# A change to a kernel

A Trainium2 kernel in raw Bass. Each change is traced through the code before it is run; then its result is given, and at the end why.

## The inputs

From the reference program:

~~~python
D_MODEL = 1024
BATCH = 1
SEQ = 256
DEPTH = 2
BLOCK = 128
HEAD_DIM = 64
N_HEADS_FOX = 16
N_HEADS_DIL = 16
WIDTH_FOX = N_HEADS_FOX * HEAD_DIM
WIDTH_DIL = N_HEADS_DIL * HEAD_DIM
DIL_PATTERNS = ((128, 1), (512, 4), (2048, 16))
N_HEADS_RET = 4
RET_QK_DIM = 256
RET_V_DIM = 512
RET_CHUNK = 128
ROT_BASE = 10000.0
EPS = 1e-6
NEG = -1e30
N_EVEN = (DEPTH + 1) // 2
N_ODD = DEPTH // 2
EVEN_IN = 4 * WIDTH_FOX + N_HEADS_FOX + 4 * WIDTH_DIL
EVEN_MIX = WIDTH_FOX + WIDTH_DIL
ODD_IN = 2 * N_HEADS_RET * RET_QK_DIM + 2 * N_HEADS_RET * RET_V_DIM
ODD_MIX = N_HEADS_RET * RET_V_DIM
f32 = jnp.float32
N_HEADS = 8
N_KV = 2
HPG = N_HEADS // N_KV
ATTN_W = N_HEADS * HEAD_DIM
KV_W = N_KV * HEAD_DIM
CONV_CH = D_MODEL - ATTN_W
CONV_W = 3
D_MIX = ATTN_W + CONV_CH
CMP_BLOCK = 32
CMP_STRIDE = 16
CMP_HIDDEN = 256
SEL_BLOCK = 64
SEL_TOPN = 16
WINDOW = 512
WIN_QBLOCK = 128
SEL_QCHUNK = 64
D_FF = 2816
N_EXPERTS = 8
TOP_K = 2
D_FF_EXPERT = 1408
N_DENSE = (DEPTH + 1) // 2
def setup_inputs(seed=0):
    out = dict(first_inputs(seed))
    for name, value in second_inputs(seed + 1).items():
        if name != "x":
            out[name + "_2"] = value
    return out
def setup_inputs(seed=0):
    import zlib
    import numpy as np
    out = dict(_drawn_inputs(seed))
    spreads = {}
    factors = {'even_norm': 4.29, 'cmp_pos_2': 4.638, 'cmp_b1_2': 8.0, 'cmp_b2_2': 8.0, 'odd_norm': 8.0}
    for name, (base, spread) in spreads.items():
        noise = np.random.default_rng([zlib.crc32(name.encode()), seed]).standard_normal(out[name].shape)
        drawn = base * np.exp(spread * noise) if base else spread * noise
        out[name] = jnp.asarray(drawn.astype(out[name].dtype))
    for name, factor in factors.items():
        out[name] = (out[name] * factor).astype(out[name].dtype)
    return out
~~~

## The kernel

This version passes the check below. Parts that the changes do not touch are left out, as marked.

~~~python
from contextlib import ExitStack
import numpy as np
import concourse.bass as bass
from concourse import mybir
P = 128
S = 256
NT = S // P
D = 1024
KD = D // P
SLOT = 2048
RING = 3
HD = 64
# ... lines 13 to 19 left out
FT = 22
NE = 8
PAIRS = NE // 2
NSMALL = 16 + 2 * 24 + NE
NEG = -1e30
SCALE = HD ** -0.5
ALPHA = (2 * DEPTH) ** 0.25
EPS, LN_EPS = 1e-6, 1e-5
F32 = mybir.dt.float32
F32R = mybir.dt.float32r
ALU = mybir.AluOpType
ACT = mybir.ActivationFunctionType
AX = mybir.AxisListType
EV_V, EV_G = (8, 20), (24, 28)
EV_OUT = 32
OD_QK, OD_V, OD_G, OD_OUT = 40, 48, 56, 64
L_IN = (72, 124)
I_KC, I_U, I_W1, I_C, I_B = 4, 5, 7, 11, 13
L_WO = (87, 139)
# ... lines 39 to 44 stand in the diff
C_ROW = C_CMP + 2 * NCMP
C_RANK = C_ROW + 2
C_IOTA = C_RANK + NE
N_CONST = C_IOTA + P
E_DIL = 0
E_CUM = E_DIL + 384
O_RET = 0
O_COS = O_RET + RH * 384
O_SIN = O_COS + S
N_EXTRA = O_SIN + S
V_EVEN, V_ODD = 0, 8
V_LN = 16
V_BF = V_LN + 4 * 16
V_POS = V_BF + 16
V_B1 = V_POS + 64
V_B2K = V_B1 + 8
V_B2V = V_B2K + 2
V_CONV = V_B2V + 128
N_VEC = V_CONV + 24
def shape_constants():
# ... lines 65 to 73 left out
    count = sum(((dist >= 0) & (dist % r == 0) & (dist <= w)).astype(np.float64)
                for w, r in ((128, 1), (512, 4), (2048, 16)))
    even[:, E_DIL:E_DIL + 384] = np.where(count > 0, np.log(np.maximum(count, 1)) / SCALE, NEG)
# ... lines 77 to 88 left out
    inv = (1.0 / (10000.0 ** np.linspace(0.0, 1.0, P))).astype(np.float32)
    ang = inv[:, None] * np.arange(S, dtype=np.float32)[None, :]
    odd[:, O_COS:O_COS + S] = np.cos(ang.astype(np.float64))
    odd[:, O_SIN:O_SIN + S] = np.sin(ang.astype(np.float64))
    c[:, C_RANK:C_RANK + NE] = NE - np.arange(NE)
    c[:, C_IOTA:C_IOTA + P] = np.arange(P)
    return c, np.stack([even, odd])
class Ticks:
    def __init__(self, eng, sem):
        self.eng, self.sem, self.n = eng, sem, 0
    def __call__(self, ins):
        ins.then_inc(self.sem, 1)
        self.n += 1
    def sync(self):
        self.eng.wait_ge(self.sem, self.n)
def build(nc, a, out):
    ctx = ExitStack()
    with ctx:
        def sb(name, shape, dt=F32):
# ... lines 108 to 114 stand in the diff
        y_at = nc.sbuf_base
        y_hi, y_lo = sb("y_hi", [P, FT, S], F32R), sb("y_lo", [P, FT, S], F32R)
        y_spare = [nc.alloc_sbuf_tensor_at(f"y_spare{j}", [P, FT, S], F32, offset=y_at + 4 * FT * S * j) for j in range(2)]
        x = sb("x", [P, NT, D])
        const = sb("const", [P, N_CONST])
        vec = sb("vec", [P, N_VEC])
        small_hi, small_lo = sb("small_hi", [P, KD, NSMALL], F32R), sb("small_lo", [P, KD, NSMALL], F32R)
        arena = sb("arena", [P, 8192])
        prob = sb("prob", [P, 2 * AHEAD, 384])
        over = sb("over", [P, 2, NT, P])
        probT = sb("probT", [P, 2, 384])
        stat = sb("stat", [P, 2 * AHEAD, 6])
        tiny = sb("tiny", [P, 256])
        part = sb("part", [P, 2, 512])
        extra = sb("extra", [P, N_EXTRA])
        def view(at, shape):
            n = int(np.prod(shape))
            names = " ".join("abc"[:len(shape)])
            return arena[:, at:at + n].rearrange(f"p ({names}) -> p {names}", **dict(zip("abc", shape)))
# ... lines 134 to 151 left out
        xc_hi, xc_lo = (t[:, 8:12, :].rearrange("p a b -> p (a b)")[:, 0:960]
                        .rearrange("p (a b c) -> p a b c", a=2, b=16) for t in (y_hi, y_lo))
        hid = extra[:, 0:120].rearrange("p (a b c) -> p a b c", a=2, b=2)
        kc2 = extra[:, 120:150]
        hid_rows = extra[0:2 * NCMP, 512:1024]
        vc2 = extra[0:NCMP, 160:288].rearrange("p (a b) -> p a b", a=2)
        gates = extra[:, 288:336].rearrange("p (a b) -> p a b", a=NT)
        c8 = part[:, 0, 0:S]
        g_ps = [ctx.enter_context(nc.psum_tensor(f"g_ps{j}", [P, 512], F32)) for j in range(3)]
        a_ps = [ctx.enter_context(nc.psum_tensor(f"a_ps{j}", [P, 512], F32)) for j in range(4)]
        o_ps = ctx.enter_context(nc.psum_tensor("o_ps", [P, 512], F32))
        zero_col = sb("zero_col", [P, 1])
        logits = extra[0:NE, 512:512 + S]
        f_acc = view(0, (NT, D))
        o_sb = view(2048, (2, D))
        upto = view(6144, (NT, S))
        sel = view(6656, (NT, 2, P))
        sel_g = view(7168, (NT, 2, P))
# ... lines 170 to 176 stand in the diff
        oyT = view(0, (16, S))
# ... lines 178 to 184 stand in the diff
        const_in, vec_in, small_in, x_in = sem("const_in"), sem("vec_in"), sem("small_in"), sem("x_in")
        extra_in, rows_in, w2_in, final_in = sem("extra_in"), sem("rows_in"), sem("w2_in"), sem("final_in")
        small_hi_done, small_done = sem("small_hi_done"), sem("small_done")
        act_own, dve_own, pool_own = sem("act_own"), sem("dve_own"), sem("pool_own")
        n_z, root_in, root_done = sem("n_z"), sem("root_in"), sem("root_done")
        n_tr, n_ev, n_hi, n_lo, h_done = sem("n_tr"), sem("n_ev"), sem("n_hi"), sem("n_lo"), sem("h_done")
        narrow_full = sem("narrow_full")
        f_in, f_exp, f_ln, f_log, f_cum, f_c8 = (sem("f_" + n) for n in ("in", "exp", "ln", "log", "cum", "c8"))
        sc_full, mx_done, ex_done, over_done = (sem(n) for n in ("sc_full", "mx_done", "ex_done", "over_done"))
        tr_done, pv_done, o_free = (sem(n) for n in ("tr_done", "pv_done", "o_free"))
        pt_done = [sem("pt_even"), sem("pt_odd")]
        gate_done, y_made, y_split = sem("gate_done"), sem("y_made"), sem("y_split")
        r_sc, r_dec, r_out, r_norm, r_tr, r_hi, r_lo = (
            sem("r_" + n) for n in ("sc", "dec", "out", "norm", "tr", "hi", "lo"))
        r_y, r_ev = sem("r_y"), sem("r_ev")
        z_pad, xc_made, xc_hi_done, xc_split = sem("z_pad"), sem("xc_made"), sem("xc_hi_done"), sem("xc_split")
        hid_copied, hid_turned, kv_full, kc_done, gates_done = (
            sem(n) for n in ("hid_copied", "hid_turned", "kv_full", "kc_done", "gates_done"))
        m_logits, m_copied = sem("m_logits"), sem("m_copied")
        m_d, m_exp, m_on, m_rank, upto_in, m_loops = (sem("m_" + n) for n in ("d", "exp", "on", "rank", "upto_in", "loops"))
        m_now, m_sel, m_x, m_xhi, m_xlo = (sem("m_" + n) for n in ("now", "sel", "x", "xhi", "xlo"))
        m_tr, m_back, m_ytr, m_yhi, m_y, m_osb, m_sct, m_acc = (
            sem("m_" + n) for n in ("tr", "back", "ytr", "yhi", "y", "osb", "sct", "acc"))
        out_done = sem("out_done")
        g_slots = [s for a0, n in ([(0, 32), (40, 24), (91, 22)]
                                   + [(L_IN[l] + c, n) for l in range(DEPTH) for c, n in ((0, 7), (I_W1, 1), (I_W1 + 3, 1), (I_C, 4))]
                                   + [(MOE + 33 * i, 22) for i in range(PAIRS)]) for s in range(a0, a0 + n)]
        g_nth = {s: sum(1 for r in g_slots if r < s and r % 3 == s % 3) for s in g_slots}
        A_L = (16, 28)
        Y_L, Y_FFN = (8, 8 + 6 + FT), 8 + 6
# ... lines 215 to 241 left out
                                         first=br in (0, 2), last=br in (1, 2),
                                         k_ready=(kc_done, l + 1) if c else None,
                                         v_ready=(g_free[j], nth + 1) if c else None))
            return jobs
        def spans(jb):
            return ((0, NCMP), (NCMP, NCMP)) if jb["mask"] == "cmp" else ((0, P), (P, S))
        pair_g = [sum(1 for m in range(FT) if (MOE + m) % 3 == j) for j in range(3)]
        def loops_of(eng):
            eng.wait_ge(m_loops, 1)
            return eng.value_load(loops[0:1, 0:1], min_val=PAIRS - 1, max_val=2 * PAIRS - 1)
        T_BANK = (o_ps, a_ps[3])
        G_AFTER = ((0,), (1,), (2, 3), (4,))
        L_STEPS = {0: (4,), 1: (5,), 2: (6,), 3: (7, 8), 4: (9, 10), 5: (11,), 6: (12,), 8: (13,), 9: (14,)}
        STEP_ROWS, STEP_TURN, STEP_KV = 4, 5, 6
        GATHER = (1, 3, 5, 7)
        block = ctx.enter_context(nc.Block())
        from_x, from_y = (x_hi, x_lo), (y_hi, y_lo)
        @block.sync
        def _(sp):
# ... lines 261 to 280 stand in the diff
        @block.gpsimd
        def _(pool):
            own = Ticks(pool, pool_own)
            pool.dma_start(small_raw, a["small"]).then_inc(small_in, 16)
            pool.dma_start(extra[:, :], a["extra"][0]).then_inc(extra_in, 16)
            own(pool.memset(zero_col[:, :], 0.0))
            own(pool.memset(tiny[:, 226:228], -0.5))
            own.sync()
            pool.memset(c8, 0.0).then_inc(z_pad, 1)
            roots = []
            def root():
                roots.append(0)
                pool.wait_ge(root_in, len(roots))
                pool.tensor_tensor(tiny[:, 228:230], tiny[:, 224:226], tiny[:, 226:228], ALU.pow).then_inc(root_done, 1)
            def split_x(i):
                for b in range(4):
                    pool.wait_ge(n_hi, 4 * i + b + 1)
                    pool.tensor_tensor(x_lo[:, 2 * b:2 * b + 2, :], xT[:, 2 * b:2 * b + 2, :],
                                       x_hi[:, 2 * b:2 * b + 2, :].bitcast(F32), ALU.subtract).then_inc(n_lo, 1)
            def split_y(made, count, src, at, n, turn=0):
                pool.wait_ge(made, count)
                own(pool.tensor_tensor(y_hi[:, at:at + n, :], src,
                                       zero_col[:, 0:1].unsqueeze(2).to_broadcast([P, n, S]), ALU.add))
                pool.wait_ge(pool_own, own.n + FT * turn)
# ... lines 305 to 310 left out
            def token_h(i, tiles=range(NT)):
# ... lines 312 to 316 left out
                for t in tiles:
                    ins = pool.tensor_tensor(x[:, t, :], x[:, t, :], row[:, 1, :], ALU.add)
# ... lines 319 to 343 left out
            for l in range(DEPTH):
# ... lines 345 to 363 left out
                if l == 0:
                    for m in range(FT):
# ... lines 366 to 378 left out
        def _(pe):
# ... lines 380 to 390 left out
            def weights(s, shape):
                kw = dict(zip("kc", shape))
                return pick((w_hi[s % RING], w_lo[s % RING]), lambda t: t[:, :].rearrange("p (k c) -> p k c", **kw))
            coming = []
            def rows_slot(s):
                pe.wait_ge(lo_done, s + 1)
# ... lines 397 to 413 left out
            def token_slot(s):
                pe.wait_ge(lo_done, s + 1)
# ... lines 416 to 418 left out
            def out_slot(s0, halves, n):
                s, c, h = s0 + n, n % 4, n // 4
                pe.wait_ge(lo_done, s + 1)
# ... lines 422 to 445 left out
            def attention(jobs, a0, outs_read, between):
                def scores(i, jb):
# ... lines 448 to 452 left out
                    for t, (at, keys) in enumerate(spans(jb)):
                        for h in range(2):
                            mm = mm32(a_ps[h][:, at:at + keys], jb["q"][h][:, t * P:(t + 1) * P],
                                      jb["k"][h][:, 0:keys], stop=jb["fox"] is None)
                        if jb["fox"] is not None:
# ... lines 458 to 463 left out
                def turn(i, jb):
# ... lines 465 to 493 left out
                for i in range(len(jobs) + 3):
                    if i < len(jobs):
                        scores(i, jobs[i])
                    if 2 <= i < len(jobs) + 2:
                        turn(i - 2, jobs[i - 2])
# ... lines 499 to 591 left out
            def feed_forward(s0):
                for m in range(FT):
                    rows_slot(s0 + m)
                for c in range(FT // 2):
                    s = s0 + FT + c
                    pe.wait_ge(lo_done, s + 1)
                    pe.wait_ge(y_split, Y_FFN + 2 * c + 2)
                    w = weights(s, (2, D))
                    for k in range(2):
                        for t in range(NT):
                            for n in range(2):
                                mm = parts_mm(a_ps[2 * t + n][:, :],
                                              pick(from_y, lambda u: u[:, 2 * c + k, t * P:(t + 1) * P]),
                                              pick(w, lambda u: u[:, k, n * 512:(n + 1) * 512]), c == 0 and k == 0,
                                              c == FT // 2 - 1 and k == 1)
                    mm.then_inc(used, 1)
            transposed_norm(2)
            for l in range(DEPTH):
# ... lines 610 to 616 left out
                def compress(kind, h):
# ... lines 618 to 621 left out
                    pe.wait_ge(lo_done, s + 1)
# ... lines 623 to 699 left out
            def experts(i, last):
# ... lines 701 to 705 left out
                def turn_hidden(c):
                    if c == 0:
                        pe.wait_ge(m_acc, 1 + 4 * i)
                    if c >= 2:
                        pe.wait_ge(m_y, c - 1 + FT // 2 * i)
                    for m in (2 * c, 2 * c + 1):
                        j = (MOE + m) % 3
                        pe.wait_ge(g_free[j], g_nth[MOE + m] + 1 + pair_g[j] * i)
                        tr = turned(a_ps[2 + c % 2][:, (m % 2) * P:(m % 2 + 1) * P], hidden_at(m))
                    tr.then_inc(m_ytr, 1)
                for m in range(FT):
                    s, e = MOE + m, m // 11
                    pe.wait_ge(lo_done, s + 1 + 33 * i)
# ... lines 719 to 726 left out
                for c in range(FT // 2):
                    s = MOE + FT + c
                    pe.wait_ge(lo_done, s + 1 + 33 * i)
                    pe.wait_ge(m_y, c + 1 + FT // 2 * i)
# ... lines 731 to 737 left out
                    if c == 0:
                        turn_hidden(FT // 2 - 1)
# ... lines 740 to 744 left out
                        else:
                            pe.wait_ge(m_xlo, 4 + q + 4 * i)
                        gather(q, o_ps)
                pe.wait_ge(m_back, 1 + i)
                pe.wait_ge(m_osb, 4 + 4 * i)
                for t in range(NT):
                    for n in range(2):
                        for e in range(2):
                            mm = mm32(a_ps[2 * t + n][:, :], back[:, e, t * P:(t + 1) * P],
                                      o_sb[:, e, n * 512:(n + 1) * 512], e == 0, e == 1)
                mm.then_inc(m_sct, 1)
            before = loops_of(pe)
            with pe.Fori(0, before) as i:
                experts(i, False)
            experts(before, True)
        @block.scalar
        def _(act):
            own = Ticks(act, act_own)
# ... lines 763 to 774 stand in the diff
                act.activation(dst, src, ACT.Copy).then_inc(g_free[s % 3], 1)
                ahead(s)
            def hi_x(i):
                for b in range(4):
                    act.wait_ge(n_ev, 4 * i + b + 1)
                    act.activation(x_hi[:, 2 * b:2 * b + 2, :], xT[:, 2 * b:2 * b + 2, :], ACT.Copy).then_inc(n_hi, 1)
            def attention(jobs, a0, between):
                def exps(i, h):
                    n, slot = 2 * (a0 + i) + h, 2 * ((a0 + i) % AHEAD) + h
                    act.wait_ge(mx_done, n + 1)
                    for t, (at, keys) in enumerate(spans(jobs[i])):
                        pr = prob[:, slot, at:at + keys]
                        ins = act.activation(pr, pr, ACT.Exp, bias=stat[:, slot, t:t + 1], scale=-1.0,
                                             accum_out=stat[:, slot, 2 + t:3 + t])
                    ins.then_inc(ex_done, 1)
                def copy_odd(i):
                    m = a0 + i
                    act.wait_ge(tr_done, 2 * m + 2)
                    if m >= 1:
                        act.wait_ge(pv_done, m)
                    p, w = (NCMP, S) if jobs[i]["mask"] == "cmp" else (P, 384)
                    act.activation(probT[0:p, 1, 0:w], a_ps[3][0:p, 0:w], ACT.Copy).then_inc(pt_done[1], 1)
# ... lines 797 to 805 left out
            split_hi(0, 0, 0)
            hi_x(0)
            for s in (1, 2):
                split_hi(s, 0, s)
            act.wait_ge(small_in, 16)
            act.activation(small_hi[:, :, :], small_raw, ACT.Copy).then_inc(small_hi_done, 1)
            act.wait_ge(n_lo, 4)
            def even_slot(s):
# ... lines 814 to 818 left out
                elif m < 8:
                    ins = act.activation(qkv[b][m // 4][:, 2 * (m % 4):2 * (m % 4) + 2, :], src, ACT.Copy)
                else:
                    for t in range(NT):
                        ins = act.activation(qkv[b][2][t][:, (m - 8) * S:(m - 7) * S], src[:, t, :], ACT.Copy)
                ins.then_inc(g_free[s % 3], 1)
                ahead(s)
# ... lines 826 to 837 left out
            for b in (0, 64):
                ins = act.activation(c8[b:b + HF, :], a_ps[1][0:HF, 0:S], ACT.Copy, scale=-1.0 / SCALE)
# ... lines 840 to 844 left out
            attention(pairs_even(1), 8, lambda i: even_slot(24 + i) if i < 8 else ahead(EV_OUT + i - 8))
            for n in range(3, 8):
                ahead(EV_OUT + n)
            hi_x(1)
            act.wait_ge(n_lo, 8)
            for s in range(OD_QK, OD_QK + 8):
                ahead(s)
            for m in range(8):
                copy_slot(OD_V + m, rv[:, :, m * S:(m + 1) * S])
            def gate_slot(u):
# ... lines 855 to 859 left out
                ahead(s)
# ... lines 861 to 863 left out
            def copy_turned(b):
                act.wait_ge(r_tr, b + 1)
                act.activation(oyT[:, 2 * b:2 * b + 2, :], T_BANK[b % 2][:, :].rearrange("p (a b) -> p a b", a=2),
                               ACT.Copy).then_inc(r_ev, 1)
# ... lines 868 to 871 left out
            for n in range(8):
                ahead(OD_OUT + n)
# ... lines 874 to 876 left out
            for l in range(DEPTH):
# ... lines 878 to 889 left out
                for g in range(NKV):
                    for d in range(2):
                        ins = act.activation(skd[64 * d:64 * d + 64, :, g, :],
                                             g_ps[s % 3][64 * g:64 * g + 64, :].rearrange("p (a b) -> p a b", a=2),
                                             ACT.Copy)
                ins.then_inc(g_free[s % 3], 1)
                ahead(s)
                copy_slot(s0 + 3, sv[:, :, :, :].rearrange("p t b d -> p t (b d)"))
                def between(i):
                    first = s0 + I_W1
                    for m in L_STEPS.get(i, ()):
                        if m == I_U:
                            act.wait_ge(xc_made, l + 1)
                            act.activation(xc_hi, xc, ACT.Copy).then_inc(xc_hi_done, 1)
                        if m in (I_U, I_U + 1):
                            copy_slot(s0 + m, cu[:, 2 * (m - I_U):2 * (m - I_U) + 2, :])
                        else:
                            ahead(s0 + m)
                    if i == STEP_ROWS:
                        act.wait_ge(used, first + 4)
                        act.activation(hid_rows, g_ps[first % 3][0:2 * NCMP, :], ACT.Copy).then_inc(hid_copied, 1)
# ... lines 911 to 920 left out
                for s in range(L_WO[l], L_WO[l] + 4):
                    ahead(s)
# ... lines 923 to 926 left out
                if l == 0:
                    for m in range(FT):
                        hidden(FFN_IN + m, FFN_IN + m)
                        ahead(FFN_IN + m)
                    for s in range(FFN_DOWN, FFN_DOWN + 11):
                        ahead(s)
                else:
                    act.wait_ge(m_d, 1)
                    act.activation(tiny[:, 100:102], tiny[:, 98:100], ACT.Exp).then_inc(m_exp, 1)
                    def next_x(q, count, bank=o_ps):
                        act.wait_ge(m_x, count)
                        act.activation(x_hi[:, 2 * q:2 * q + 2, :], bank[:, :].rearrange("p (a b) -> p a b", a=2),
                                       ACT.Copy).then_inc(m_xhi, 1)
                    before = loops_of(act)
                    for q in range(4):
                        next_x(q, q + 1, a_ps[q])
                    def experts(i, last):
                        act.wait_ge(m_tr, 1 + i)
                        act.activation(back[:, :, :], o_ps[:, :].rearrange("p (a b) -> p a b", a=2), ACT.Copy).then_inc(m_back, 1)
                        def y_high(c):
                            act.wait_ge(m_ytr, c + 1 + FT // 2 * i)
                            act.activation(y_hi[:, 2 * c:2 * c + 2, 0:P],
                                           a_ps[2 + c % 2][:, 0:S].rearrange("p (a b) -> p a b", a=2), ACT.Copy).then_inc(m_yhi, 1)
                        for m in range(FT):
                            s = MOE + m
                            if m % 2 == 0 and m >= 4:
# ... lines 953 to 959 stand in the diff
                            if c in (6, 10):
                                e = c // 10
# ... lines 962 to 968 stand in the diff
                    with act.Fori(0, before) as i:
                        experts(i, False)
                    experts(before, True)
        @block.vector
        def _(dve):
            own = Ticks(dve, dve_own)
            def split_lo(s, turn, slot):
                if s >= N_SLOTS:
                    return
# ... lines 978 to 987 stand in the diff
                    own.sync()
            roots = []
            def inverse_root():
                a_, y, t = (tiny[:, c:c + 2] for c in (224, 228, 230))
                roots.append(0)
                dve.wait_ge(root_done, len(roots))
                chain(lambda: dve.tensor_tensor(t, y, y, ALU.mult),
                      lambda: dve.tensor_tensor(t, t, a_, ALU.mult),
                      lambda: dve.tensor_scalar(t, t, -0.5, 1.5, ALU.mult, ALU.add),
                      lambda: dve.tensor_tensor(y, y, t, ALU.mult))
                return y
            def rms():
                for t in range(NT):
                    own(dve.tensor_tensor_reduce(z[:, t, :], x[:, t, :], x[:, t, :], 1.0, 0.0, ALU.mult, ALU.add,
                                                 tiny[:, 192 + t:193 + t]))
                own.sync()
                dve.tensor_scalar(tiny[:, 224:226], tiny[:, 192:194], 1.0 / D, EPS, ALU.mult, ALU.add).then_inc(root_in, 1)
                return inverse_root()
            def moments(src, eps):
# ... lines 1007 to 1015 left out
                dve.tensor_scalar(tiny[:, 224:226], var, eps, None, ALU.add).then_inc(root_in, 1)
# ... lines 1017 to 1022 left out
            def gain_rows(i, gain, bias):
                for b in range(4):
                    dve.wait_ge(n_tr, 4 * i + b + 1)
                    for j in range(2):
                        k = 2 * b + j
                        ins = dve.tensor_scalar(xT[:, k, :], a_ps[b][:, j * S:(j + 1) * S], vec[:, gain + k:gain + k + 1],
                                                None if bias is None else vec[:, bias + k:bias + k + 1],
                                                ALU.mult, *(() if bias is None else (ALU.add,)))
                    ins.then_inc(n_ev, 1)
                while later:
                    ahead(later.pop())
            later = []
            def add_residual(s0, halves, scale, between=None):
                for n in range(4 * halves):
                    if n >= 4 * (halves - 1):
# ... lines 1038 to 1040 left out
                        own(dve.scalar_tensor_tensor(xs, xs, scale, a_ps[c][:, :].rearrange("p (a b) -> p a b", a=2),
                                                     ALU.mult, ALU.add))
                    if n == 4 * halves - 1:
                        later.append(s0 + n)
                    else:
                        ahead(s0 + n)
# ... lines 1047 to 1049 left out
            def router():
# ... lines 1051 to 1068 left out
                best(on1, mx[0])
                chain(lambda: dve.scalar_tensor_tensor(lg, on1, NEG, lg, ALU.mult, ALU.add))
                best(on2, mx[1])
                dve.tensor_tensor(tiny[:, 98:100], mx[1], mx[0], ALU.subtract).then_inc(m_d, 1)
                dve.tensor_tensor(lg, on1, on2, ALU.add).then_inc(m_on, 1)
                dve.wait_ge(m_exp, 1)
                w1_, w2_, den = tiny[:, 102:104], tiny[:, 104:106], tiny[:, 106:108]
                chain(lambda: dve.tensor_scalar(den, tiny[:, 100:102], 1.0, None, ALU.add),
                      lambda: dve.reciprocal(w1_, den),
                      lambda: dve.tensor_tensor(w2_, w1_, tiny[:, 100:102], ALU.mult),
                      lambda: dve.tensor_tensor(on1, on1, wide(w1_), ALU.mult),
                      lambda: dve.tensor_tensor(on2, on2, wide(w2_), ALU.mult))
                for half in range(2):
                    own(dve.tensor_tensor(ranks[:, 1, :, half * NE:(half + 1) * NE], on1, on2, ALU.add))
                dve.wait_ge(h_done, 4)
                dve.memset(f_acc[:, :, :], 0.0).then_inc(m_acc, 1)
                dve.wait_ge(m_rank, 1)
                most = tiny[0:1, 110:111]
                chain(lambda: dve.tensor_tensor(gate, a_ps[1][:, 0:32].rearrange("p (a b) -> p a b", a=2)[:, :, 0:NE], lg, ALU.mult),
# ... lines 1088 to 1094 stand in the diff
                dve.wait_ge(m_now, 1 + count)
                iota = const[:, C_IOTA:C_IOTA + P]
                for t in range(NT):
                    for e in range(2):
                        r, g = (ranks_now[:, c, t, e:e + 1] for c in range(2))
                        dve.tensor_scalar(sel[:, t, e, :], iota, r, None, ALU.is_equal).then_inc(m_sel, 1)
                        dve.tensor_scalar(sel_g[:, t, e, :], iota, r, g, ALU.is_equal, ALU.mult).then_inc(m_sel, 1)
            def attention(jobs, a0, group_out, between):
                def largest(i, jb):
                    dve.wait_ge(sc_full, a0 + i + 1)
                    table = {"causal": const[:, C_CAUSAL:C_CAUSAL + 384], "dil": extra[:, E_DIL:E_DIL + 384],
                             "cmp": const[:, C_CMP:C_CMP + 2 * NCMP]}[jb["mask"]]
                    for h in range(2):
                        n, slot = a0 + i, 2 * ((a0 + i) % AHEAD) + h
                        if n >= AHEAD:
                            dve.wait_ge(tr_done, 2 * (n - AHEAD + 1))
                        for t, (at, keys) in enumerate(spans(jb)):
                            ins = dve.tensor_tensor_reduce(prob[:, slot, at:at + keys], a_ps[h][:, at:at + keys],
                                                           table[:, at:at + keys], -SCALE, 3e38, ALU.add, ALU.min,
                                                           stat[:, slot, t:t + 1])
                        ins.then_inc(mx_done, 1)
                def inverse_sums(i, jb):
# ... lines 1117 to 1121 left out
                    if jb["gate"] is not None:
# ... lines 1123 to 1157 left out
            for s in range(RING):
                split_lo(s, 0, s)
            dve.wait_ge(small_hi_done, 1)
            dve.tensor_tensor(small_lo[:, :, :], small_raw, small_hi[:, :, :].bitcast(F32), ALU.subtract).then_inc(small_done, 1)
            for s in range(4):
                ahead(s)
            f, u_, ab, e_, l_, lf = (tiny[:, c:c + 32] for c in (0, 32, 64, 96, 128, 160))
            dve.wait_ge(narrow_full, 1)
            for t in range(NT):
                own(dve.tensor_tensor(f[:, HF * t:HF * t + HF], a_ps[0][:, 32 * t:32 * t + HF], vec[:, V_BF:V_BF + HF], ALU.add))
# ... lines 1168 to 1172 left out
            dve.tensor_scalar(e_, e_, 1.0, None, ALU.add).then_inc(f_ln, 1)
# ... lines 1174 to 1176 left out
            for s in range(4, 12):
                ahead(s)
# ... lines 1179 to 1186 left out
            def with_gates(i):
                if i < 8:
                    if i < 4:
                        even_y(i, oT)
                    ahead(EV_G[0] + i)
                else:
                    ahead(EV_OUT + i - 8)
                    if i > 8:
                        even_y(i - 5, oT2)
            attention(pairs_even(0), 0, outputs_to(oT), lambda i: ahead(12 + i) if i < 11 else None)
            ahead(23)
# ... lines 1198 to 1202 left out
            ahead(EV_OUT + 3)
# ... lines 1204 to 1211 left out
            for s in range(OD_QK, OD_QK + 8):
# ... lines 1213 to 1222 left out
                own(dve.tensor_tensor(dst[:, 1, :], ss[:, 0, :], cc[:, 1, :], ALU.add))
                own.sync()
                ahead(s)
            for s in range(OD_V, OD_V + 8):
                ahead(s)
# ... lines 1228 to 1241 left out
            for h in range(RH):
                decayed(h)
                for u in G_AFTER[h]:
                    ahead(OD_G + u)
# ... lines 1246 to 1255 left out
            for u in range(5, 8):
                ahead(OD_G + u)
# ... lines 1258 to 1270 left out
            for l in range(DEPTH):
# ... lines 1272 to 1277 left out
                for s in range(s0, s0 + 4):
                    ahead(s)
# ... lines 1280 to 1283 left out
                def blocks(s, ps):
                    dve.wait_ge(used, s + 1)
                    for kind in range(2):
                        pos = V_POS + 32 * l + 16 * kind
                        for g in range(NKV):
                            for par in range(2):
                                for half in range(2):
                                    src = ps[64 * g:64 * g + 64, kind, :].rearrange(
                                        "p (n r two) -> p r n two", two=2, r=8)[:, :, half:half + NCMP, par]
                                    to = slice(64 * par, 64 * par + 64)
                                    ins = dve.tensor_tensor(
                                        xc[to, kind, 8 * half:8 * half + 8, g * NCMP:(g + 1) * NCMP], src,
                                        vec[to, pos + 8 * half:pos + 8 * half + 8].unsqueeze(2)
                                        .to_broadcast([64, 8, NCMP]), ALU.add)
# ... lines 1298 to 1308 left out
                def convolved(s, ps, k):
# ... lines 1310 to 1312 left out
                    for tap in range(3):
                        for q in range(2):
# ... lines 1315 to 1318 left out
                            else:
                                own(dve.scalar_tensor_tensor(yp[:, q, :], src, w, yp[:, q, :], ALU.mult, ALU.add))
# ... lines 1321 to 1323 left out
                def between(i):
                    if i == STEP_KV:
                        j, _ = kv_turn(l)
                        dve.wait_ge(kv_full, l + 1)
                        dve.tensor_scalar(kc2[:, :], g_ps[j][:, 0:30], vec[:, V_B2K + l:V_B2K + l + 1], None,
                                          ALU.add).then_inc(kc_done, 1)
                        dve.tensor_tensor(vc2[:, :, :], g_ps[j][0:NCMP, 128:256].rearrange("p (a b) -> p a b", a=2),
                                          vec[0:NCMP, V_B2V + 64 * l:V_B2V + 64 * (l + 1)].unsqueeze(1)
                                          .to_broadcast([NCMP, 2, HD]), ALU.add).then_inc(g_free[j], 1)
                    for m in L_STEPS.get(i, ()):
# ... lines 1334 to 1341 left out
                        ahead(s)
                def outputs(g):
                    if g < 4:
                        dve.tensor_copy(soT[:, g, :], o_ps[:, 0:S]).then_inc(o_free, 1)
                    else:
# ... lines 1347 to 1349 left out
                        dve.tensor_tensor(part[:, g % 2, 0:S], o_ps[:, 0:S], soT[:, g, :], ALU.add).then_inc(y_made, 1)
# ... lines 1351 to 1355 left out
                def hidden(s, u0, m, count):
                    j, yp = s % 3, part[:, m % 2, 0:S]
                    dve.wait_ge(gate_done, count)
                    dve.wait_ge(y_split, u0 - 1)
                    dve.tensor_tensor(yp, gate_view(s)[:, 0:S], g_ps[j][:, S:2 * S], ALU.mult).then_inc(g_free[j], 1)
                if l == 0:
                    for m in range(FT):
                        hidden(FFN_IN + m, Y_FFN + m, m, m + 1)
                        ahead(FFN_IN + m)
                    dve.wait_ge(h_done, 2)
                    for s in range(FFN_DOWN, FFN_DOWN + 10):
                        ahead(s)
                    later.append(FFN_DOWN + 10)
                    dve.wait_ge(used, FFN_DOWN + 11)
                    for t in range(NT):
                        for n in range(2):
                            xs = x[:, t, n * 512:(n + 1) * 512]
                            own(dve.scalar_tensor_tensor(xs, xs, ALPHA, a_ps[2 * t + n][:, :], ALU.mult, ALU.add))
# ... lines 1374 to 1377 left out
                before = loops_of(dve)
                def next_x(q, count, bank=o_ps):
                    dve.wait_ge(m_xhi, count)
                    dve.tensor_tensor(x_lo[:, 2 * q:2 * q + 2, :], bank[:, :].rearrange("p (a b) -> p a b", a=2),
                                      x_hi[:, 2 * q:2 * q + 2, :].bitcast(F32), ALU.subtract).then_inc(m_xlo, 1)
                for q in range(4):
                    next_x(q, q + 1, a_ps[q])
                def experts(i, last):
                    def y_low(c):
                        dve.wait_ge(m_yhi, c + 1 + FT // 2 * i)
                        dve.tensor_tensor(y_lo[:, 2 * c:2 * c + 2, 0:P],
                                          a_ps[2 + c % 2][:, 0:S].rearrange("p (a b) -> p a b", a=2),
                                          y_hi[:, 2 * c:2 * c + 2, 0:P].bitcast(F32), ALU.subtract).then_inc(m_y, 1)
                    for m in range(FT):
                        s = MOE + m
                        if m % 2 == 0 and m >= 4:
                            y_low((m - 4) // 2)
                        dve.wait_ge(gate_done, FT + m + 1 + FT * i)
                        if m >= 8:
# ... lines 1397 to 1403 stand in the diff
                    for c in range(11):
                        if c < 2:
                            y_low(9 + c)
                        if c in (6, 10):
                            e = c // 10
# ... lines 1409 to 1415 stand in the diff
                    dve.wait_ge(m_sct, 1 + i)
                    dve.wait_ge(m_acc, 1 + 4 * i)
                    for t in range(NT):
                        for n in range(2):
                            fa = f_acc[:, t, n * 512:(n + 1) * 512]
                            dve.tensor_tensor(fa, fa, a_ps[2 * t + n][:, :], ALU.add).then_inc(m_acc, 1)
                with dve.Fori(0, before) as i:
                    experts(i, False)
                experts(before, True)
                dve.wait_ge(m_acc, 5 + 4 * before)
                for t in range(NT):
                    own(dve.scalar_tensor_tensor(x[:, t, :], x[:, t, :], ALPHA, f_acc[:, t, :], ALU.mult, ALU.add))
                own.sync()
            layer_norm()
            dve.wait_ge(rows_in, 80)
            dve.wait_ge(n_z, 14)
            own(dve.tensor_tensor(x[:, 1, :], z[:, 1, :], row[:, 0, :], ALU.mult))
            own.sync()
            dve.tensor_tensor(x[:, 1, :], x[:, 1, :], row[:, 1, :], ALU.add).then_inc(h_done, 1)
def in_slots(w):
    n = w.shape[1] // S
    return w.reshape(KD, P, n, S).transpose(2, 1, 0, 3).reshape(n, P, SLOT)
def out_slots_of(w):
    h = w.shape[0] // D
    return w.reshape(h, KD, P, 4, S).transpose(0, 3, 2, 1, 4).reshape(4 * h, P, SLOT)
def ffn_slots(wg, wu, wd):
    gu = np.stack([wg.reshape(KD, P, FT, P), wu.reshape(KD, P, FT, P)], 3)
    return np.concatenate([gu.transpose(2, 1, 0, 3, 4).reshape(FT, P, SLOT),
                           wd.reshape(FT // 2, 2, P, D).transpose(0, 2, 1, 3).reshape(FT // 2, P, SLOT)])
def lay_out(i):
# ... lines 1446 to 1454 left out
    for l in range(DEPTH):
# ... lines 1456 to 1459 left out
        for kind in range(2):
            w.append(i["cmp_w1_2"][l, kind].reshape(2, KD, P, S).transpose(0, 2, 1, 3).reshape(2, P, SLOT))
# ... lines 1462 to 1475 left out
    pick = [[i[f"{n}_{c}_2"] if l is None else i[f"{n}_{c}_2"][l] for c in "gb"] for n, l in norms]
# ... lines 1477 to 1483 left out
            vec[:, V_POS + 32 * l + 16 * kind:V_POS + 32 * l + 16 * kind + 16] = tiles(i["cmp_pos_2"][l, kind])
            vec[:, V_B1 + 4 * l + 2 * kind:V_B1 + 4 * l + 2 * kind + 2] = tiles(i["cmp_b1_2"][l, kind])
            two = i["cmp_w2_2"][l, kind].reshape(2, P, HD).transpose(1, 0, 2)
            w2[l, :, kind, :, :HD] = two
            if kind == 0:
                w2[l, :, kind, :, HD:] = two
        vec[:, V_B2K + l] = np.tile(i["cmp_b2_2"][l, 0], 2)
        vec[:, V_B2V + 64 * l:V_B2V + 64 * (l + 1)] = i["cmp_b2_2"][l, 1][None]
        for tap in range(3):
            vec[:, V_CONV + 12 * l + 4 * tap:V_CONV + 12 * l + 4 * tap + 4] = tiles(i["conv_w_2"][l, tap])
    const, extra = shape_constants()
    return {
        "x": i["x"][0], "w": np.concatenate(w), "const": const, "extra": extra, "vec": vec, "w2": w2,
        "small": np.ascontiguousarray(np.concatenate(small, 1).reshape(KD, P, NSMALL).transpose(1, 0, 2)),
        "rows_final": np.ascontiguousarray(np.broadcast_to(i["final_norm"], (P, D))),
        "rows": np.ascontiguousarray(np.broadcast_to(np.array(pick)[:, :, None], (5, 2, P, D))),
    }
def kernel(**inputs):
# ... lines 1502 to 1508 stand in the diff
    r = run_bass_kernel_spmd(nc, [{k + "_dram": v for k, v in arrays.items()}], core_ids=[0])
    return r.results[0]["out_dram"]
~~~

## The check

Each version is built for the chip and then run in the instruction-level simulator with its race detector on. The run must end, and the outputs must be finite and agree with the reference within bounds. A version can fail by a data race, a semaphore race, a deadlock, NaN or inf, wrong values, a read of memory that it has not written, or a refusal by the build. The simulator fills memory that was never written with NaN and refuses most reads of bytes that still belong to an earlier tile. The race detector takes semaphore waits and drains, with what follows from them, as order. Queue order serves between TensorE's matmuls and transposes, except in the row-tile case below; on another engine it does not order a compute instruction's write after an earlier compute instruction's read, whatever the distance. It also counts as data races, when nothing orders them, two engines on one PSUM bank and 32-partition quadrant, reads included; two matmuls from different row tiles of one tiling mode into one bank and quadrant; and two Pool instructions in which different Q7 cores both read or both write the same 16 partitions, the cores being counted from each operand's start partition. A wait on an engine's compute instruction covers its earlier compute instructions. Most reads of SBUF or PSUM bytes last written under another tensor's name are refused, padding included.

## Change 1, to the kernel above

~~~diff
--- before.py
+++ after.py
@@ -39,6 +39,12 @@
 FFN_IN, FFN_DOWN = 91, 113
 MOE = 143
 N_SLOTS = MOE + PAIRS * 33
+PLACES = 4
+PAIR_PLACES = [0, 1, 2, 3] * 6 + [0, 1, 2] * 3
+PLACE = [s % PLACES for s in range(MOE)] + PAIR_PLACES * (PAIRS + 1)
+NTH_LOAD = [sum(1 for r in range(s) if PLACE[r] == PLACE[s]) for s in range(len(PLACE))]
+LAST_THERE = [max([r for r in range(s) if PLACE[r] == PLACE[s]], default=None) for s in range(len(PLACE))]
+PAIR_LOADS = [PAIR_PLACES.count(p) for p in range(PLACES)]
 C_ID = 0
 C_CAUSAL = C_ID + P
 C_CMP = C_CAUSAL + 384
@@ -108,7 +114,7 @@
             return ctx.enter_context(nc.sbuf_tensor(name, shape, dt))
         def sem(name):
             return ctx.enter_context(nc.semaphore(name))
-        raw = [sb(f"raw{j}", [P, SLOT]) for j in range(RING)]
+        raw = [sb(f"raw{j}", [P, SLOT]) for j in range(PLACES)]
         w_hi = [sb(f"w_hi{j}", [P, SLOT], F32R) for j in range(RING)]
         w_lo = [sb(f"w_lo{j}", [P, SLOT], F32R) for j in range(RING)]
         x_hi, x_lo = sb("x_hi", [P, KD, S], F32R), sb("x_lo", [P, KD, S], F32R)
@@ -170,7 +176,7 @@
         back = view(7680, (2, S))
         ranks = extra[:, 336:400].rearrange("p (a b c) -> p a b c", a=2, b=NT)
         ranks_now = extra[:, 400:408].rearrange("p (a b c) -> p a b c", a=2, b=NT)
-        loops = sb("loops", [1, 1], mybir.dt.int32)
+        loops = sb("loops", [1, 2], mybir.dt.int32)
         def gate_view(s):
             flat = prob[:, :, :].rearrange("p a b -> p (a b)")
             return flat[:, (s % 3) * 512:(s % 3 + 1) * 512]
@@ -178,7 +184,7 @@
         def hidden_at(m):
             return part[:, m % 8 // 4, (m % 4) * P:(m % 4 + 1) * P]
         ident = const[:, C_ID:C_ID + P]
-        raw_in = [sem(f"raw_in{j}") for j in range(RING)]
+        raw_in = [sem(f"raw_in{j}") for j in range(PLACES)]
         hi_done, lo_done = sem("hi_done"), sem("lo_done")
         used = sem("used")
         g_free = [sem(f"g_free{j}") for j in range(3)]
@@ -261,20 +267,19 @@
             sp.dma_start(x[:, :, :], a["x"].rearrange("(t p) d -> p t d", p=P)).then_inc(x_in, 16)
             sp.dma_start(const[:, :], a["const"]).then_inc(const_in, 16)
             sp.dma_start(vec[:, :], a["vec"]).then_inc(vec_in, 16)
-            for s in range(RING):
-                sp.dma_start(raw[s][:, :], a["w"][s]).then_inc(raw_in[s], 16)
-            with sp.Fori(1, N_SLOTS // RING) as i:
-                for j in range(RING):
-                    sp.wait_ge(lo_done, RING * (i - 1) + j + 1)
-                    sp.dma_start(raw[j][:, :], a["w"][RING * i + j]).then_inc(raw_in[j], 16)
-            for s in range(N_SLOTS // RING * RING, N_SLOTS):
-                sp.wait_ge(lo_done, s - RING + 1)
-                sp.dma_start(raw[s % RING][:, :], a["w"][s]).then_inc(raw_in[s % RING], 16)
-            more = loops_of(sp) - (PAIRS - 1)
-            with sp.Fori(0, more * (33 // RING)) as i:
-                for j in range(RING):
-                    sp.wait_ge(lo_done, N_SLOTS - RING + j + 1 + RING * i)
-                    sp.dma_start(raw[(N_SLOTS + j) % RING][:, :], a["w"][MOE + j + RING * i]).then_inc(raw_in[(N_SLOTS + j) % RING], 16)
+            def load(s, to, turn=0):
+                if LAST_THERE[to] is not None:
+                    sp.wait_ge(lo_done, LAST_THERE[to] + 1 + turn)
+                sp.dma_start(raw[PLACE[to]][:, :], a["w"][s]).then_inc(raw_in[PLACE[to]], 16)
+            for s in range(MOE + PLACES):
+                load(s, s)
+            sp.wait_ge(m_loops, 1)
+            rounds = sp.value_load(loops[0:1, 1:2], min_val=1, max_val=2)
+            with sp.Fori(0, rounds) as i:
+                for s in range(MOE + PLACES, N_SLOTS):
+                    load(s, s, (N_SLOTS - MOE) * i)
+                for s in range(MOE, MOE + PLACES):
+                    load(s, s + N_SLOTS - MOE, (N_SLOTS - MOE) * i)
             sp.wait_ge(h_done, 6)
             sp.dma_start(out.rearrange("b (t p) d -> p (b t) d", p=P), x[:, :, :]).then_inc(out_done, 16)
             sp.wait_ge(out_done, 16)
@@ -763,12 +768,13 @@
             def split_hi(s, turn, slot):
                 if s >= N_SLOTS:
                     return
-                act.wait_ge(raw_in[s % RING], 16 * (s // RING + 1) + 16 * turn)
+                p = PLACE[s]
+                act.wait_ge(raw_in[p], 16 * (NTH_LOAD[s] + 1) + 16 * PAIR_LOADS[p] * turn)
                 if s >= RING:
                     act.wait_ge(used, slot - RING + 1)
-                act.activation(w_hi[s % RING][:, :], raw[s % RING][:, :], ACT.Copy).then_inc(hi_done, 1)
+                act.activation(w_hi[s % RING][:, :], raw[PLACE[s]][:, :], ACT.Copy).then_inc(hi_done, 1)
             def ahead(s, turn=0):
-                split_hi(s + RING, turn, s + RING * (1 + turn))
+                split_hi(s + RING, turn, s + RING + 33 * turn)
             def copy_slot(s, dst):
                 act.wait_ge(used, s + 1)
                 src = g_ps[s % 3][:, :].rearrange("p (a b) -> p a b", a=2)
@@ -953,7 +959,7 @@
                                 y_high((m - 4) // 2)
                             act.wait_ge(used, s + 1 + 33 * i)
                             act.activation(gate_view(s)[:, 0:P], g_ps[s % 3][:, 0:P], ACT.Silu).then_inc(gate_done, 1)
-                            ahead(s, 11 * i)
+                            ahead(s, i)
                         for c in range(11):
                             if c < 2:
                                 y_high(9 + c)
@@ -962,7 +968,7 @@
                                 act.wait_ge(used, MOE + FT + (6 if e == 0 else 11) + 33 * i)
                                 act.activation(o_sb[:, e, 0:512], a_ps[2 * e][:, :], ACT.Copy).then_inc(m_osb, 1)
                             if not (last and c >= 8):
-                                ahead(MOE + FT + c, 11 * i)
+                                ahead(MOE + FT + c, i)
                             if c in GATHER and not last:
                                 q = GATHER.index(c)
                                 next_x(q, 5 + q + 4 * i)
@@ -978,10 +984,10 @@
                 dve.wait_ge(hi_done, slot + 1)
                 if s >= RING:
                     dve.wait_ge(used, slot - RING + 1)
-                dve.tensor_tensor(w_lo[s % RING][:, :], raw[s % RING][:, :], w_hi[s % RING][:, :].bitcast(F32),
+                dve.tensor_tensor(w_lo[s % RING][:, :], raw[PLACE[s]][:, :], w_hi[s % RING][:, :].bitcast(F32),
                                   ALU.subtract).then_inc(lo_done, 1)
             def ahead(s, turn=0):
-                split_lo(s + RING, turn, s + RING * (1 + turn))
+                split_lo(s + RING, turn, s + RING + 33 * turn)
             def chain(*steps):
                 for step in steps:
                     own(step())
@@ -1088,7 +1094,8 @@
                       lambda: dve.tensor_scalar(ranks[:, 0, :, 0:NE], gate, -1.0, None, ALU.add),
                       lambda: dve.tensor_scalar(ranks[:, 0, :, NE:2 * NE], gate, -1.0 - P, None, ALU.add),
                       lambda: dve.tensor_reduce(most, a_ps[1][0:1, 32:32 + NE], AX.X, ALU.max),
-                      lambda: dve.tensor_scalar(most, most, P + 0.5, float(PAIRS), ALU.is_gt, ALU.mult))
+                      lambda: dve.tensor_scalar(most, most, P + 0.5, float(PAIRS), ALU.is_gt, ALU.mult),
+                      lambda: dve.tensor_scalar(loops[0:1, 1:2], most, 1.0 / PAIRS, 1.0, ALU.mult, ALU.add))
                 dve.tensor_scalar(loops[0:1, 0:1], most, float(PAIRS - 1), None, ALU.add).then_inc(m_loops, 1)
             def select(at, count):
                 dve.tensor_copy(ranks_now[:, :, :, :], ranks[:, :, :, at]).then_inc(m_now, 1)
@@ -1397,7 +1404,7 @@
                             dve.wait_ge(m_ytr, (m - 8) // 2 + 1 + FT // 2 * i)
                         dve.tensor_tensor(hidden_at(m), gate_view(s)[:, 0:P], g_ps[s % 3][:, P:2 * P],
                                           ALU.mult).then_inc(g_free[s % 3], 1)
-                        ahead(s, 11 * i)
+                        ahead(s, i)
                         if m == 11 and not last:
                             dve.wait_ge(m_tr, 1 + i)
                             select(bass.ds(2 * i + 2, 2), 1 + i)
@@ -1409,7 +1416,7 @@
                             dve.wait_ge(used, MOE + FT + (6 if e == 0 else 11) + 33 * i)
                             dve.tensor_copy(o_sb[:, e, 512:D], a_ps[2 * e + 1][:, :]).then_inc(m_osb, 1)
                         if not (last and c >= 8):
-                            ahead(MOE + FT + c, 11 * i)
+                            ahead(MOE + FT + c, i)
                         if c in GATHER and not last:
                             q = GATHER.index(c)
                             next_x(q, 5 + q + 4 * i)
@@ -1502,7 +1509,8 @@
     import concourse.bacc as bacc
     from concourse.bass_utils import run_bass_kernel_spmd
     arrays = lay_out(inputs)
-    nc = bacc.Bacc("TRN2", target_bir_lowering=False, num_devices=1)
+    nc = bacc.Bacc("TRN2", target_bir_lowering=False, num_devices=1,
+                   dynamic_dma_scratch_size=8192)
     aps = {k: nc.dram_tensor(k + "_dram", v.shape, F32, kind="ExternalInput").ap() for k, v in arrays.items()}
     out = nc.dram_tensor("out_dram", (1, S, D), F32, kind="ExternalOutput").ap()
     build(nc, aps, out)
~~~

### Trace

1. The hunks in order.
 - Constants: `PLACES = 4`, `PAIR_PLACES`, `PLACE`, `NTH_LOAD`, `LAST_THERE`, `PAIR_LOADS`.
 - `raw` grows from 3 to 4 tensors of 8192 B a partition.
 - `loops` becomes [1, 2] int32.
 - `raw_in` becomes 4 semaphores.
 - SP: the three load loops become `load(s, to, turn)`, a static run and a `Fori(0, rounds)`; `rounds` comes from `loops[0:1, 1:2]`.
 - ACT `split_hi` waits by place and reads `raw[PLACE[s]]`; slot is now `s + RING + 33 * turn`.
 - The ACT calls `ahead(s, 11 * i)` become `ahead(s, i)`, twice.
 - DVE `split_lo` reads `raw[PLACE[s]]`; its `ahead` changes the same way, with two calls.
 - The router writes `loops[0:1, 1:2]`.
 - `Bacc` gets `dynamic_dma_scratch_size=8192`.

2. The tables. `PAIR_PLACES` has 24 + 9 = 33 entries: places 0, 1, 2 nine times each and place 3 six times, so `PAIR_LOADS = [9, 9, 9, 6]`. N_SLOTS = 143 + 132 = 275 and `PLACE` has 143 + 165 = 308 entries, so the largest index, `to` = 278, is inside. Near the border, slots 139..146 take places 3, 0, 1, 2, 0, 1, 2, 3.

3. Space. The fourth `raw` costs 8192 B and the scratch gives 8192 B back if the argument sets the carveout, whose default the Trainium skill puts at 16 KiB. The visible tensors, assuming RH = 4, NCMP = 15 and AHEAD = 3 (lines left out):
 - raw 32768, w 49152, x parts 16384, y 45056, x 8192, const 2720, vec 1288: 155560.
 - small 4608, arena 32768, prob 9216, over 2048, probT 3072, stat 144, tiny 1024, part 4096, extra 8192: 65168.
 - zero_col 4 and loops 8.
 The total is 220740 B, against 229376 − 8192 = 221184. Rounding each tensor to 32 B gives about 220832. The net growth beyond the exchange is 4 B in `loops`, which such rounding would absorb. The sum rests on hidden constants, but those were already bounded by the earlier layout. `y_at` follows tensors whose sizes are multiples of 8192 B, so the y aliases stay aligned. Pool's visible DMAs are ordinary row loads; no growth in descriptors appears.

4. SP loads, first trips. `load(0..3)` finds `LAST_THERE` None. `load(4)` waits `lo_done >= 1`, the split of slot 0 in place 0. At the border, 143 waits 141 (slot 140), 144 waits 142, 145 waits 143 and 146 waits 140 (slot 139). Each wait names the last reader of that place. Does it cover ACT's read too? DVE's split has `dve.wait_ge(hi_done, slot + 1)` before its `lo_done` increment, so ACT's copy is ordered as well. No race on `raw`.

5. The loop. With i = 0, s = 147 is pair index 4, place 0, last 143: wait 144. A middle trip, index 27 (s = 170), is place 0, last index 24 (s = 167): wait 168. Index 3 of the second pair, s = 179, is place 3, last index 23 (s = 166): wait 167. The tail positions 275..278 have last 272, 273, 274, 265: waits 273, 274, 275, 266. With i = 1, s = 147 waits 144 + 132 = 276, the split of stream position 275, which is where round 0's tail put w[143]. The stream is continuous.

6. Does ACT wait for the right load? For s = 147, `NTH_LOAD` counts place 0: slots 0, 4, ..., 140 are 36, plus 143, giving 37; the wait is 16 · 38, the thirty-eighth load. At the end of a pair, `ahead(MOE + FT + 8, i)` splits s = 176, index 0 of the next pair, with count `NTH_LOAD[143] + 9` plus 9·i. At i = 3 this asks for the place-0 load of stream position 275, issued in round 0's tail. The next pass uses s = 146 with turn 4: 36 or so earlier loads grow by 6·4 = 24, matching place 3's six loads a pair. Data: pair content in `w` must repeat from MOE when turn reaches 4, and the tail reloads `a["w"][143..146]`, then 147 onward. For turns 1..3 stream position s + 33·turn is loaded from `a["w"]` at that same index. The weights match.

7. `used` and the w ring. The old slot was `s + 3 * (1 + 11i)` = s + 3 + 33i, and the new one is the same value. `s % RING` is unchanged over pairs since 33 is a multiple of 3.

8. Semaphore race on `raw_in`? The Trainium skill warns that two DMAs in flight on one semaphore can mix their 16 increments. Each load of a place waits for the DVE split of that place's previous load, which itself followed ACT's wait for the full count, so only one is in flight per semaphore. Closed.

9. Deadlock at `sp.wait_ge(m_loops, 1)`? Before it SP issues 0..146. Splits ahead of the router reach at most slot 142 + 3 = 145, so all needed loads are out. After it, every load waits for a split at least three positions earlier, and splits go in order, so no cycle arises. The last round's tail needs `lo_done` 275 for one round or 407 for two. The final pair stops at c = 7, splitting s = 165 + 7 + 3 = 175, the pair's last; totals are 143 + 33·4 = 275 and 143 + 33·8 = 407. Position 277 waits exactly 275 or 275 + 132 = 407. Met.

10. The four last prefetches have no consumer. Their overwrite is ordered by `lo_done`, and nobody reads those bytes afterwards. They are issued before the output store; a check on outstanding DMA increments at the end is not shown.

11. `loops[0:1, 1:2]`. `most` is 0 or 4; 4 · 0.25 + 1 = 2, otherwise 1. Both are exact and lie within `min_val=1, max_val=2`. The write is a DVE fp32-to-int32 write into SBUF like its neighbour. `chain` runs `own(step())`, whose sync tail falls in an omitted line; even apart from it, the following DVE instruction increments `m_loops`, and a wait on that covers earlier DVE instructions. SP waits on it before the load, so the new word is written and ordered. `before` stays 3 or 7, matching rounds 1 or 2.

12. Weighing. The semaphore count is near 90, below the 256 on the core, of which some are reserved. The riskiest new access is the reload of a place across the round border; `sp.wait_ge(lo_done, LAST_THERE[to] + 1 + turn)` closes it with 276 at position 279. What remains open is the exact space total and the unconsumed prefetches, neither of which shows a fault. The forecast is a pass.

Verdict before the run: it passes the check (chance of passing: 85 in 100).

### Result

The version passed the check. It also gave the right result on a Trainium2 chip.

## Why change 1 passed

A near version deadlocked:

~~~text
DeadlockException: Deadlock detected!
simulate(): machine quiescent with 5 timeline(s) still parked — deadlock:
  The program has branches, so an instruction said to be still to come may never run.
  Core 0: SP is stuck at I-15561 (FusedRegOps, just before kernel.py:279): lo_done (Sem105) is 275 and must be >= 276. Everything found on this core that adds to it has run; DVE I-15493 (TensorTensor, kernel.py:984) is the last in program order.
  Core 0: ACT is stuck at I-15545 (EventSemaphore, just after kernel.py:966): barrier_Pool_Activation_PE_DVE_SP_release (Sem97) is 0 and must be >= 1. PL I-15554 (EventSemaphore) would add 4, but comes 1 instruction after I-15553, where PL is stuck.
[cut]
~~~

From that version to this one:

~~~diff
--- before.py
+++ after.py
@@ -177,5 +177,5 @@
         ranks = extra[:, 336:400].rearrange("p (a b c) -> p a b c", a=2, b=NT)
         ranks_now = extra[:, 400:408].rearrange("p (a b c) -> p a b c", a=2, b=NT)
-        loops = sb("loops", [1, 1], mybir.dt.int32)
+        loops = sb("loops", [1, 2], mybir.dt.int32)
         def gate_view(s):
             flat = prob[:, :, :].rearrange("p a b -> p (a b)")
@@ -268,14 +268,17 @@
             sp.dma_start(const[:, :], a["const"]).then_inc(const_in, 16)
             sp.dma_start(vec[:, :], a["vec"]).then_inc(vec_in, 16)
-            for s in range(N_SLOTS):
-                if LAST_THERE[s] is not None:
-                    sp.wait_ge(lo_done, LAST_THERE[s] + 1)
-                sp.dma_start(raw[PLACE[s]][:, :], a["w"][s]).then_inc(raw_in[PLACE[s]], 16)
-            more = loops_of(sp) - (PAIRS - 1)
-            with sp.Fori(0, more) as i:
-                for j in range(33):
-                    p = PLACE[N_SLOTS + j]
-                    sp.wait_ge(lo_done, LAST_THERE[N_SLOTS + j] + 1 + 33 * i)
-                    sp.dma_start(raw[p][:, :], a["w"][MOE + j + 33 * i]).then_inc(raw_in[p], 16)
+            def load(s, to, turn=0):
+                if LAST_THERE[to] is not None:
+                    sp.wait_ge(lo_done, LAST_THERE[to] + 1 + turn)
+                sp.dma_start(raw[PLACE[to]][:, :], a["w"][s]).then_inc(raw_in[PLACE[to]], 16)
+            for s in range(MOE + PLACES):
+                load(s, s)
+            sp.wait_ge(m_loops, 1)
+            rounds = sp.value_load(loops[0:1, 1:2], min_val=1, max_val=2)
+            with sp.Fori(0, rounds) as i:
+                for s in range(MOE + PLACES, N_SLOTS):
+                    load(s, s, (N_SLOTS - MOE) * i)
+                for s in range(MOE, MOE + PLACES):
+                    load(s, s + N_SLOTS - MOE, (N_SLOTS - MOE) * i)
             sp.wait_ge(h_done, 6)
             sp.dma_start(out.rearrange("b (t p) d -> p (b t) d", p=P), x[:, :, :]).then_inc(out_done, 16)
@@ -1092,5 +1095,6 @@
                       lambda: dve.tensor_scalar(ranks[:, 0, :, NE:2 * NE], gate, -1.0 - P, None, ALU.add),
                       lambda: dve.tensor_reduce(most, a_ps[1][0:1, 32:32 + NE], AX.X, ALU.max),
-                      lambda: dve.tensor_scalar(most, most, P + 0.5, float(PAIRS), ALU.is_gt, ALU.mult))
+                      lambda: dve.tensor_scalar(most, most, P + 0.5, float(PAIRS), ALU.is_gt, ALU.mult),
+                      lambda: dve.tensor_scalar(loops[0:1, 1:2], most, 1.0 / PAIRS, 1.0, ALU.mult, ALU.add))
                 dve.tensor_scalar(loops[0:1, 0:1], most, float(PAIRS - 1), None, ALU.add).then_inc(m_loops, 1)
             def select(at, count):
~~~

The tightest place is the end of SP's load stream, where a wait may ask for a split that never comes. The last loads are closed by `LAST_THERE[to] + 1 + turn`: in one round positions 275 to 278 wait for `lo_done` at 273, 274, 275 and 266. The splits total 143 + 33·4 = 275, so all are met; in two rounds the limit is 407 = 275 + 132.

The near version's message puts SP at `lo_done` 275 needing 276. Its extra loop waits 273, 274, 275 and 266 for j = 0 to 3; j = 4 reuses place 0 (position 275), so it asks for 276. That is the wait SP stands at. ACT is parked just after its last `o_sb` copy and every split had run, so this was a one-round run, where `more` is 3 − 3 = 0.

The body was therefore entered although its count was 0, likely because the loop tests after the body; no printed line or skill page says so. The older loop, entered once, waited only 273, 274 and 275, all met, which protected it. Here `rounds` is 1 or 2, never 0, and the body holds only loads whose waits are met. The deciding rule, from code and message: every wait in a body that runs must be reached by increments.

The trace in hindsight. The forecast was right. Step 9 decided it: "Position 277 waits exactly 275 or 275 + 132 = 407", which recounts correctly against 275 and 407 splits. Step 11 rightly gives rounds of 1 or 2, but the trace never asks what a loop with count 0 does, which is what the near version met. Step 1 counts three old load loops on SP, but the diff removes four, two static and two `Fori`. Step 6 says that for turns 1..3 the weights come from "that same index"; at turn 3, positions 275 to 277 come from `a["w"][143..145]`, as the sentence before it allows. Another false count, in step 6: "36 or so earlier loads" for s = 146; place 3 holds slots 3 to 139, which is 35, and the conclusion is unharmed. Step 3 assumed RH, NCMP and AHEAD. Step 11 wrongly says that the sync tail of `chain` falls in an omitted line: `own.sync()` is printed right after the lines that stand in the diff, and the step's other argument holds without it. The pass settles the space doubt and the unconsumed prefetches of step 10. Two rounds: no run printed shows that path.

To carry over. When a prefetch loop takes a runtime trip count, check the waits its body makes if it is entered at the smallest count, zero included, against the increments that really arrive. Here a count that starts at 1, with every wait at or below 275, is what holds.
